# A change to a kernel

A Trainium2 kernel in Tile. Each change is traced through the code before it is run; then its result is given, and at the end why.

## The inputs

From the reference program:

~~~python
D_MODEL = 1024
BATCH = 1
SEQ = 1024
DEPTH = 1
FOX_HEAD_DIM = 64
FOX_HEADS = (D_MODEL // 2) // FOX_HEAD_DIM
FOX_WIDTH = FOX_HEADS * FOX_HEAD_DIM
RET_HEAD_DIM = 128
RET_HEADS = (D_MODEL - FOX_WIDTH) // RET_HEAD_DIM
RET_WIDTH = RET_HEADS * RET_HEAD_DIM
MIX_WIDTH = FOX_WIDTH + RET_WIDTH
D_FF = 256 * int(math.ceil(8 * D_MODEL / 3 / 256))
CONV_WIDTH = 3
Q_BLOCK = 128
RET_CHUNK = 128
ROPE_BASE = 10000.0
LN_EPS = 1e-5
GN_EPS = 1e-6
ALPHA = (2 * DEPTH) ** 0.25
BETA = (8 * DEPTH) ** -0.25
IN_SIZES = [FOX_WIDTH, FOX_WIDTH, FOX_WIDTH, FOX_HEADS,
            RET_WIDTH, RET_WIDTH, RET_WIDTH, RET_WIDTH]
IN_COLS = sum(IN_SIZES)
IN_SPLITS = [int(v) for v in np.cumsum(IN_SIZES)[:-1]]
kernel_name = "fox_retnet_hymba_deepnorm_adaln_layer"
_drawn_inputs = setup_inputs
def setup_inputs(seed: int = 0) -> dict:
    key = jax.random.key(seed)
    ks = jax.random.split(key, 16)
    f32 = jnp.float32
    x = jax.random.normal(ks[0], (BATCH, SEQ, D_MODEL), f32)
    c = jax.random.normal(ks[1], (BATCH, D_MODEL), f32)
    w_ada = jax.random.normal(ks[2], (DEPTH, D_MODEL, 6 * D_MODEL), f32) * D_MODEL ** -0.5
    b_ada = 0.01 * jax.random.normal(ks[3], (DEPTH, 6 * D_MODEL), f32)
    col_scale = np.ones((IN_COLS,), np.float32)
    fv0 = 2 * FOX_WIDTH
    col_scale[fv0:fv0 + FOX_WIDTH] = BETA
    rv0 = 3 * FOX_WIDTH + FOX_HEADS + 2 * RET_WIDTH
    col_scale[rv0:rv0 + RET_WIDTH] = BETA
    w_in = (jax.random.normal(ks[4], (DEPTH, D_MODEL, IN_COLS), f32)
            * D_MODEL ** -0.5 * jnp.asarray(col_scale))
    b_f = 2.0 + 0.1 * jax.random.normal(ks[5], (DEPTH, FOX_HEADS), f32)
    w_out = jax.random.normal(ks[6], (DEPTH, MIX_WIDTH, D_MODEL), f32) * MIX_WIDTH ** -0.5 * BETA
    ln1_g = 1.0 + 0.02 * jax.random.normal(ks[7], (DEPTH, D_MODEL), f32)
    ln1_b = 0.02 * jax.random.normal(ks[8], (DEPTH, D_MODEL), f32)
    w_up = jax.random.normal(ks[9], (DEPTH, D_MODEL, 2 * D_FF), f32) * D_MODEL ** -0.5 * BETA
    conv_w = jax.random.normal(ks[10], (DEPTH, CONV_WIDTH, 2 * D_FF), f32) * CONV_WIDTH ** -0.5
    conv_b = 0.02 * jax.random.normal(ks[11], (DEPTH, 2 * D_FF), f32)
    w_down = jax.random.normal(ks[12], (DEPTH, D_FF, D_MODEL), f32) * D_FF ** -0.5 * BETA
    ln2_g = 1.0 + 0.02 * jax.random.normal(ks[13], (DEPTH, D_MODEL), f32)
    ln2_b = 0.02 * jax.random.normal(ks[14], (DEPTH, D_MODEL), f32)
    return {"x": x, "c": c, "w_ada": w_ada, "b_ada": b_ada, "w_in": w_in,
            "b_f": b_f, "w_out": w_out, "ln1_g": ln1_g, "ln1_b": ln1_b,
            "w_up": w_up, "conv_w": conv_w, "conv_b": conv_b, "w_down": w_down,
            "ln2_g": ln2_g, "ln2_b": ln2_b}
def setup_inputs(seed=0):
    import zlib
    import numpy as np
    out = dict(_drawn_inputs(seed))
    spreads = {}
    factors = {'b_ada': 8.0,
     'b_f': 64.0,
     'ln1_g': 7.872,
     'ln1_b': 8.283,
     'conv_b': 8.0,
     'ln2_g': 7.517,
     'ln2_b': 7.871}
    for name, (base, spread) in spreads.items():
        noise = np.random.default_rng([zlib.crc32(name.encode()), seed]).standard_normal(out[name].shape)
        drawn = base * np.exp(spread * noise) if base else spread * noise
        out[name] = __import__('jax').numpy.asarray(drawn.astype(out[name].dtype))
    for name, factor in factors.items():
        out[name] = (out[name] * factor).astype(out[name].dtype)
    return out
~~~

## The kernel

This version passes the check below.

~~~python
from contextlib import ExitStack
import concourse.bass as bass
import concourse.tile as tile
from concourse import mybir
from concourse.masks import make_identity
from concourse._compat import with_exitstack
F32 = mybir.dt.float32
F32R = mybir.dt.float32r
BF16 = mybir.dt.bfloat16
I32 = mybir.dt.int32
AF = mybir.ActivationFunctionType
ALU = mybir.AluOpType
P = 128
S = 1024
D = 1024
NT = S // P
ND = D // P
FH = 8
RH = 4
DFF = 2816
NFF = DFF // P
ALPHA = 2.0 ** 0.25
LN_EPS = 1e-5
GN_EPS = 1e-6
BIG = 1e30
@with_exitstack
def kernel_body(
    ctx: ExitStack,
    tc: tile.TileContext,
    x: bass.AP,
    xT: bass.AP,
    cT: bass.AP,
    ada1: bass.AP,
    ada2: bass.AP,
    b_cols: bass.AP,
    b_rows: bass.AP,
    w_ret: bass.AP,
    w_v: bass.AP,
    b_f: bass.AP,
    w_qk: bass.AP,
    w_out: bass.AP,
    ln1_cols: bass.AP,
    ln_rows: bass.AP,
    w_up: bass.AP,
    conv: bass.AP,
    w_down: bass.AP,
    trig: bass.AP,
    decay: bass.AP,
    rcols: bass.AP,
    out: bass.AP,
):
    nc = tc.nc
    PS = bass.MemoryType.PSUM
    cp = ctx.enter_context(tc.tile_pool(name="cp", bufs=1))
    sp = ctx.enter_context(tc.tile_pool(name="sp", bufs=1))
    dp = ctx.enter_context(tc.tile_pool(name="dp", bufs=1, space=bass.MemoryType.DRAM))
    NB = {"H": 16, "VM": 10, "R": 3, "X": 16, "S": 2, "T": 4}
    def slot(tag, shape, dtype, name):
        return sp.tile(shape, dtype, tag=tag, bufs=NB[tag], name=name)
    def tmp(shape, dtype, name):
        return sp.tile(shape, dtype, tag="T", bufs=4, name=name)
    def small(shape, name):
        return sp.tile(shape, F32, tag="s", bufs=24, name=name)
    def f(ap):
        return ap.bitcast(F32)
    ident = cp.tile([P, P], F32, tag="ident", name="ident")
    make_identity(nc, ident)
    identb = cp.tile([P, P], BF16, tag="identb", name="identb")
    nc.vector.tensor_copy(identb, ident)
    ones = cp.tile([P, P], F32, tag="ones", name="ones")
    nc.vector.memset(ones, 1.0)
    maskb = cp.tile([P, P], BF16, tag="maskb", name="maskb")
    nc.gpsimd.memset(maskb, 0.0)
    nc.gpsimd.affine_select(
        out=maskb, in_=maskb, pattern=[[-1, P]], compare_op=ALU.is_ge,
        fill=BIG, base=0, channel_multiplier=1,
    )
    tri = cp.tile([P, P], F32, tag="tri", name="tri")
    nc.gpsimd.memset(tri, 1.0)
    nc.gpsimd.affine_select(
        out=tri, in_=tri, pattern=[[1, P]], compare_op=ALU.is_ge,
        fill=0.0, base=0, channel_multiplier=-1,
    )
    cs = cp.tile([P, ND], F32, tag="cs", name="cs")
    nc.sync.dma_start(cs, cT)
    bcol = cp.tile([P, 4, ND], F32, tag="bcol", name="bcol")
    nc.sync.dma_start(bcol, b_cols)
    cse = small([P, ND], "cse")
    nc.scalar.activation(cse, cs, AF.Exp, scale=-1.0)
    nc.vector.tensor_scalar(out=cse, in0=cse, scalar1=1.0, scalar2=None, op0=ALU.add)
    nc.vector.reciprocal(cse, cse)
    nc.vector.tensor_tensor(out=cs, in0=cs, in1=cse, op=ALU.mult)
    for i in (0, 2):
        nc.vector.tensor_scalar(
            out=bcol[:, i, :], in0=bcol[:, i, :], scalar1=1.0, scalar2=None, op0=ALU.add
        )
    mod2 = cp.tile([P, 2, ND], F32, tag="mod2", name="mod2")
    g_row = cp.tile([P, D], F32, tag="g_row", name="g_row")
    def rsqrt(y, t, n, name):
        nc.vector.tensor_scalar(
            out=y.bitcast(I32), in0=t.bitcast(I32), scalar1=-0.5,
            scalar2=float(0x5F3759DF), op0=ALU.mult, op1=ALU.add,
        )
        w = small([P, n], f"w{name}")
        for _ in range(3):
            if n == 1:
                nc.vector.scalar_tensor_tensor(
                    out=w, in0=y, scalar=t, in1=y, op0=ALU.mult, op1=ALU.mult
                )
            else:
                nc.vector.tensor_tensor(out=w, in0=y, in1=y, op=ALU.mult)
                nc.vector.tensor_tensor(out=w, in0=w, in1=t, op=ALU.mult)
            nc.vector.tensor_scalar(
                out=w, in0=w, scalar1=-0.5, scalar2=1.5, op0=ALU.mult, op1=ALU.add
            )
            nc.vector.tensor_tensor(out=y, in0=y, in1=w, op=ALU.mult)
    ps = ctx.enter_context(tc.tile_pool(name="ps", bufs=1, space=PS))
    def bank2(name):
        return ps.tile([P, 1024], F32, tag="A", bufs=2, name=name)
    def bank(name):
        return ps.tile([P, 512], F32, tag="B", bufs=4, name=name)
    def bcast_rows(src, n):
        return bass.AP(tensor=src.tensor, offset=src.offset, ap=[[0, P], [1, n]])
    gates = dp.tile([2, D], F32, tag="gates", name="gates")
    def mod_part(m, k, st):
        if k == 0:
            st["acc"] = slot("VM", [P, D], F32, f"macc{m}")
        acc = st["acc"]
        a = st["a"]
        if k == 0:
            nc.vector.tensor_scalar(
                out=acc, in0=a, scalar1=cs[:, 0:1], scalar2=None, op0=ALU.mult
            )
        else:
            nc.vector.scalar_tensor_tensor(
                out=acc, in0=a, scalar=cs[:, k:k + 1], in1=acc,
                op0=ALU.mult, op1=ALU.add,
            )
    def mod_end(m, acc):
        if m < 2:
            pt = bank(f"mc{m}")
            for j in range(ND):
                nc.tensor.matmul(
                    pt[:, j:j + 1], acc[:, j * P:(j + 1) * P], ones[:, 0:1],
                    start=True, stop=True,
                )
            nc.vector.tensor_tensor(
                out=mod2[:, m, :], in0=pt[:, :ND], in1=bcol[:, 2 + m, :], op=ALU.add
            )
            return
        row = slot("R", [1, D], F32, f"grow{m}")
        nc.sync.dma_start(row, b_rows[m - 2:m - 1, :])
        for n in range(2):
            sl = slice(n * 512, (n + 1) * 512)
            pt = bank(f"mr{m}_{n}")
            nc.tensor.matmul(pt[0:1, :], ones[:, 0:1], acc[:, sl], start=True, stop=True)
            nc.vector.tensor_tensor(
                out=row[:, sl], in0=row[:, sl], in1=pt[0:1, :], op=ALU.add
            )
        nc.sync.dma_start(gates[m - 2:m - 1, :], row)
    hhi, hlo = [], []
    def ret_w(h, j, raw):
        tag = "X" if h % 2 == 0 else "VM"
        w = slot(tag, [P, 2, 512], F32R, f"wr{h}_{j}")
        nc.scalar.copy(w[:, 0, :], raw)
        nc.gpsimd.tensor_tensor(
            out=w[:, 1, :], in0=raw, in1=f(w[:, 0, :]), op=ALU.subtract
        )
        return w
    def three(pt, ahi, alo, whi, wlo, start, stop):
        nc.tensor.matmul(pt, ahi, whi, start=start, stop=False)
        nc.tensor.matmul(pt, ahi, wlo, start=False, stop=False)
        nc.tensor.matmul(pt, alo, whi, start=False, stop=stop)
    fa = [bank2(f"fa{i}") for i in range(2)]
    first = [fa[0][:, :512], fa[0][:, 512:], fa[1][:, :512], fa[1][:, 512:]]
    first += [bank(f"fb{i}") for i in range(3)]
    w0 = []
    mod1 = cp.tile([P, ND, 2], F32, tag="mod1", name="mod1")
    def h_slice(j):
        a = [slot("VM", [P, 4, 256], F32, f"ada1_{j}_{k}") for k in range(2)]
        for k in range(2):
            nc.sync.dma_start(a[k], ada1[j, :, 4 * k:4 * k + 4, :])
        xt = slot("X", [P, S], F32, f"xt{j}")
        nc.sync.dma_start(xt, xT[j * P:(j + 1) * P, :])
        raw = slot("R", [P, 512], F32, f"wrr0_{j}")
        nc.sync.dma_start(raw, w_ret[0, :, j, :])
        acc = tmp([P, 256], F32, f"acc1_{j}")
        for k in range(ND):
            src = a[k // 4][:, k % 4, :]
            if k == 0:
                nc.vector.tensor_scalar(
                    out=acc, in0=src, scalar1=cs[:, 0:1], scalar2=None, op0=ALU.mult
                )
            else:
                nc.vector.scalar_tensor_tensor(
                    out=acc, in0=src, scalar=cs[:, k:k + 1], in1=acc,
                    op0=ALU.mult, op1=ALU.add,
                )
        return acc, xt, raw
    def h_mod(j, acc, xt, raw):
        pt = bank(f"m1_{j}")
        for i in range(2):
            nc.tensor.matmul(
                pt[:, i:i + 1], acc[:, i * P:(i + 1) * P], ones[:, 0:1],
                start=True, stop=True,
            )
            nc.scalar.activation(
                mod1[:, j, i:i + 1], pt[:, i:i + 1], AF.Identity, bias=bcol[:, i, j:j + 1]
            )
        nc.scalar.activation(
            xt, xt, AF.Identity, scale=mod1[:, j, 0:1], bias=mod1[:, j, 1:2]
        )
        hi = slot("H", [P, S], F32R, f"hhi{j}")
        lo = slot("H", [P, S], F32R, f"hlo{j}")
        nc.scalar.copy(hi, xt)
        nc.gpsimd.tensor_tensor(out=lo, in0=xt, in1=f(hi), op=ALU.subtract)
        hhi.append(hi)
        hlo.append(lo)
        w0.append(ret_w(0, j, raw))
    hs = [h_slice(0), h_slice(1)]
    h_mod(0, *hs[0])
    for j in range(ND):
        if j + 2 < ND:
            hs.append(h_slice(j + 2))
        hi, lo = hhi[j], hlo[j]
        for c in range(7):
            if c == 3 and j + 1 < ND:
                h_mod(j + 1, *hs[j + 1])
            t = hi[:, c * P:(c + 1) * P]
            nc.tensor.matmul(first[c], t, w0[j][:, 0, :], start=(j == 0), stop=False)
            nc.tensor.matmul(first[c], t, w0[j][:, 1, :], start=False, stop=False)
        for c in range(7):
            nc.tensor.matmul(first[c], lo[:, c * P:(c + 1) * P], w0[j][:, 0, :],
                             start=False, stop=(j == ND - 1))
    tr = slot("S", [P, 2, NT, 64], F32, "trig")
    nc.sync.dma_start(tr, trig)
    dec = slot("S", [P, RH, P], F32, "dec")
    nc.sync.dma_start(dec, decay)
    rc = cp.tile([P, 3, RH], F32, tag="rc", name="rc")
    nc.sync.dma_start(rc, rcols)
    mixR = dp.tile([RH, P, S], F32, tag="mixR", name="mixR")
    def ret_load(h, j, ws):
        raw = slot("R", [P, 2, 512], F32, f"wrr{h}_{j}")
        nc.sync.dma_start(raw, w_ret[h, :, j:j + 2, :])
        ws.append(ret_w(h, j, raw[:, 0, :]))
        ws.append(ret_w(h, j + 1, raw[:, 1, :]))
    def ret_proj(h, c, ws, part, pt):
        if part == 0:
            pt = bank2(f"rp{h}_{c}")[:, :512]
        for j in range(4 * part, 4 * part + 4):
            three(pt, hhi[j][:, c * P:(c + 1) * P], hlo[j][:, c * P:(c + 1) * P],
                  ws[j][:, 0, :], ws[j][:, 1, :], j == 0, j == ND - 1)
        return pt
    def ret_evac(h, c, pt, st):
        row = st["st"][c // 2][:, c % 2, :]
        nc.scalar.copy(row, pt)
        qk = row[:, 0:256].rearrange("p (a b d) -> p a b d", a=2, b=2)
        cos = tr[:, 0, c, :]
        sb = tr[:, 1, c, :].unsqueeze(1).to_broadcast([P, 2, 64])
        t2 = tmp([P, 2, 2, 64], F32, f"rt{h}_{c}")
        nc.gpsimd.tensor_tensor(out=t2[:, :, 0, :], in0=qk[:, :, 1, :], in1=sb, op=ALU.mult)
        nc.gpsimd.tensor_tensor(out=t2[:, :, 1, :], in0=qk[:, :, 0, :], in1=sb, op=ALU.mult)
        nc.vector.tensor_tensor(
            out=qk, in0=qk, in1=cos.unsqueeze(1).unsqueeze(1).to_broadcast([P, 2, 2, 64]),
            op=ALU.mult,
        )
        nc.vector.tensor_tensor(
            out=qk[:, :, 0, :], in0=qk[:, :, 0, :], in1=t2[:, :, 0, :], op=ALU.subtract
        )
        nc.vector.tensor_tensor(
            out=qk[:, :, 1, :], in0=qk[:, :, 1, :], in1=t2[:, :, 1, :], op=ALU.add
        )
    def ret_a(h, c, st):
        row = st["st"][c // 2][:, c % 2, :]
        pq = bank(f"pq{h}_{c}")
        nc.tensor.transpose(pq[:, 0:128], row[:, 0:P], ident)
        nc.tensor.transpose(pq[:, 128:256], row[:, P:2 * P], ident)
        qkT = tmp([P, 256], F32, f"qkT{h}_{c}")
        nc.scalar.copy(qkT, pq[:, 0:256])
        st["qkT", c] = qkT
        if c < NT - 1:
            kz = sp.tile([P, P], F32, tag="kz", bufs=1, name=f"kz{h}_{c}")
            nc.vector.tensor_scalar(
                out=kz, in0=row[:, P:2 * P], scalar1=rc[:, 0, h:h + 1], scalar2=None,
                op0=ALU.mult,
            )
            st["kz"] = kz
    def ret_b(h, c, st):
        row = st["st"][c // 2][:, c % 2, :]
        qkT, v = st["qkT", c], row[:, 2 * P:3 * P]
        pS = bank(f"pS{h}_{c}")
        nc.tensor.matmul(pS[:, 0:128], qkT[:, 128:256], qkT[:, 0:128], start=True, stop=True)
        if c < NT - 1:
            nc.tensor.matmul(pS[:, 128:256], st["kz"], v, start=True, stop=True)
        sT = sp.tile([P, P], F32, tag="sT", bufs=1, name=f"sT{h}_{c}")
        nc.vector.tensor_tensor(out=sT, in0=pS[:, 0:128], in1=dec[:, h, :], op=ALU.mult)
        st["sT"] = sT
        if c < NT - 1:
            R = sp.tile([P, P], F32, tag="Rs", bufs=2, name=f"R{h}_{c}")
            if c == 0:
                nc.vector.tensor_copy(R, pS[:, 128:256])
            else:
                nc.vector.scalar_tensor_tensor(
                    out=R, in0=st["R"][-1], scalar=rc[:, 1, h:h + 1], in1=pS[:, 128:256],
                    op0=ALU.mult, op1=ALU.add,
                )
            st["R"].append(R)
    def ret_c(h, c, st):
        row = st["st"][c // 2][:, c % 2, :]
        q, k, v, g = (row[:, i * P:(i + 1) * P] for i in range(4))
        po = bank(f"po{h}_{c}")
        nc.tensor.matmul(po[:, 0:128], st["sT"], v, start=True, stop=(c == 0))
        if c > 0:
            nc.tensor.matmul(
                po[:, 0:128], st["qkT", c][:, 0:128], st["R"][c - 1], start=False, stop=True
            )
        bs = small([P, 6], f"bs{h}_{c}")
        nc.vector.bn_stats(out=bs, in_=po[:, 0:128])
        nc.scalar.copy(q, po[:, 0:128])
        nc.vector.bn_aggr(out=st["mv"][:, c, :], in_=bs)
        nc.scalar.activation(k, g, AF.Exp, scale=-1.0)
        nc.vector.tensor_scalar(out=k, in0=k, scalar1=1.0, scalar2=None, op0=ALU.add)
        nc.vector.reciprocal(k, k)
        nc.vector.tensor_tensor(out=g, in0=g, in1=k, op=ALU.mult)
    def ret_norm(h, st):
        t = small([P, NT], f"gt{h}")
        nc.vector.tensor_scalar(
            out=t, in0=st["mv"][:, :, 1], scalar1=rc[:, 2, h:h + 1], scalar2=None,
            op0=ALU.mult,
        )
        nc.vector.tensor_scalar(
            out=t, in0=t, scalar1=rc[:, 2, h:h + 1], scalar2=GN_EPS,
            op0=ALU.mult, op1=ALU.add,
        )
        r = small([P, NT], f"gr{h}")
        rsqrt(r, t, NT, f"g{h}")
        nc.vector.tensor_scalar(
            out=r, in0=r, scalar1=rc[:, 2, h:h + 1], scalar2=None, op0=ALU.mult
        )
        for c in range(NT):
            row = st["st"][c // 2][:, c % 2, :]
            o, g = row[:, 0:P], row[:, 3 * P:4 * P]
            nc.vector.tensor_scalar(
                out=o, in0=o, scalar1=st["mv"][:, c, 0:1], scalar2=r[:, c:c + 1],
                op0=ALU.subtract, op1=ALU.mult,
            )
            nc.gpsimd.tensor_tensor(out=o, in0=o, in1=g, op=ALU.mult)
    def ret_out(h, st):
        for half in range(2):
            pt = bank(f"py{h}_{half}")
            for i in range(4):
                c = half * 4 + i
                nc.tensor.transpose(
                    pt[:, i * P:(i + 1) * P], st["st"][c // 2][:, c % 2, 0:P], ident
                )
            for q in range(2):
                yt = tmp([P, 256], F32, f"yt{h}_{half}_{q}")
                nc.scalar.copy(yt, pt[:, q * 256:(q + 1) * 256])
                s0 = half * 512 + q * 256
                nc.sync.dma_start(mixR[h, :, s0:s0 + 256], yt)
    wv = []
    def v_load(j):
        raw = slot("R", [P, 2, 520], F32, f"wvr{j}")
        nc.sync.dma_start(raw, w_v[:, j:j + 2, :])
        for i in range(2):
            w = slot("X", [P, 2, 520], F32R, f"wv{j + i}")
            nc.scalar.copy(w[:, 0, :], raw[:, i, :])
            nc.gpsimd.tensor_tensor(
                out=w[:, 1, :], in0=raw[:, i, :], in1=f(w[:, 0, :]), op=ALU.subtract
            )
            wv.append(w)
    sts = []
    def ret_state(h):
        sts.append({
            "st": [slot("X", [P, 2, 512], F32, f"rst{h}_{i}") for i in range(4)],
            "mv": sp.tile([P, NT, 2], F32, tag="mv", bufs=2, name=f"mv{h}"),
            "R": [],
        })
    mst = {}
    items = []
    for n in range(RH * NT):
        items.append((n, ret_a, n))
        if n > 0:
            items.append((n, ret_c, n - 1))
            if n % NT == 0:
                items.append((n, ret_norm, n - 1))
            if n % NT == 2:
                items.append((n, ret_out, n - 3))
        items.append((n, ret_b, n))
    last = RH * NT - 1
    items += [(last, ret_c, last), (last, ret_norm, last), (last + 5, ret_out, last)]
    items = [t for t in items if t[2] >= 0]
    def emit(m, count):
        if items and m - items[0][0] >= 2:
            count += 2
        while count > 0 and items and items[0][0] <= m:
            _, fn, n = items.pop(0)
            h, c = divmod(n, NT)
            if fn in (ret_norm, ret_out):
                fn(h, sts[h])
            else:
                fn(h, c, sts[h])
                count -= 1
    def mod_load(n):
        m, k = divmod(n, ND)
        if m < 4:
            mst["next"] = slot("R", [P, D], F32, f"ada2_{m}_{k}")
            nc.sync.dma_start(mst["next"], ada2[m, k])
    def mod_piece(n):
        m, k = divmod(n, ND)
        if m < 4:
            mst["a"] = mst["next"]
            mod_load(n + 1)
            mod_part(m, k, mst)
            if k == ND - 1:
                mod_end(m, mst["acc"])
    ret_state(0)
    for c in range(7):
        ret_evac(0, c, first[c], sts[0])
    ws, nws = w0, []
    for j in range(0, ND, 2):
        ret_load(1, j, nws)
    mod_load(0)
    for m in range(NT - 1, RH * NT):
        h, c = divmod(m, NT)
        if c == 0:
            ret_state(h)
            ws, nws = nws, []
        pt = ret_proj(h, c, ws, 0, None)
        emit(m - 1, 2)
        ret_proj(h, c, ws, 1, pt)
        ret_evac(h, c, pt, sts[h])
        emit(m - 1, 1)
        if m >= NT:
            mod_piece(m - NT)
        if h > 0 and 3 <= c < 7:
            if h < RH - 1:
                ret_load(h + 1, 2 * (c - 3), nws)
            else:
                v_load(2 * (c - 3))
    def fox_w(h):
        raw = slot("R", [P, ND, P], F32, f"wqkr{h}")
        nc.sync.dma_start(raw, w_qk[h])
        whi = slot("X", [P, ND, P], F32R, f"wqh{h}")
        wlo = slot("X", [P, ND, P], F32R, f"wql{h}")
        nc.scalar.copy(whi, raw)
        nc.gpsimd.tensor_tensor(out=wlo, in0=raw, in1=f(whi), op=ALU.subtract)
        return whi, wlo
    bfb = cp.tile([P, FH], F32, tag="bfb", name="bfb")
    nc.sync.dma_start(bfb, bcast_rows(b_f, FH))
    L = cp.tile([P, NT, FH], F32, tag="L", name="L")
    V2 = [slot("VM", [P, NT, P], F32R, f"V2_{h}") for h in range(FH)]
    cum_d = dp.tile([64, P], F32, tag="cum_d", name="cum_d")
    def v_proj(c, n):
        n0, n1 = (0, 256) if n == 0 else (256, 520)
        pt = bank2(f"vp{c}_{n}") if c % 2 else bank(f"vp{c}_{n}")
        for j in range(ND):
            three(pt[:, :n1 - n0], hhi[j][:, c * P:(c + 1) * P],
                  hlo[j][:, c * P:(c + 1) * P],
                  wv[j][:, 0, n0:n1], wv[j][:, 1, n0:n1], j == 0, j == ND - 1)
        if n == 1:
            nc.vector.tensor_tensor(
                out=L[:, c, :], in0=pt[:, 256:264], in1=bfb, op=ALU.add
            )
        for i in range(4):
            h = 4 * n + i
            a, b = (0, 64) if h % 2 == 0 else (64, 0)
            nc.scalar.copy(V2[h][:, c, a:a + 64], pt[:, i * 64:(i + 1) * 64])
            nc.vector.tensor_tensor(
                out=V2[h][:, c, b:b + 64], in0=pt[:, i * 64:(i + 1) * 64],
                in1=f(V2[h][:, c, a:a + 64]), op=ALU.subtract,
            )
    def lt(name):
        return sp.tile([P, NT, FH], F32, tag="lt", bufs=4, name=name)
    def log_forget():
        e = lt("le")
        nc.scalar.activation(e, L, AF.Abs)
        nc.scalar.activation(e, e, AF.Exp, scale=-1.0)
        z = lt("lz")
        nc.vector.tensor_scalar(out=z, in0=e, scalar1=2.0, scalar2=None, op0=ALU.add)
        nc.vector.reciprocal(z, z)
        nc.vector.tensor_tensor(out=z, in0=z, in1=e, op=ALU.mult)
        z2 = lt("lz2")
        nc.vector.tensor_tensor(out=z2, in0=z, in1=z, op=ALU.mult)
        nc.vector.tensor_scalar(
            out=e, in0=z2, scalar1=1.0 / 17.0, scalar2=1.0 / 15.0, op0=ALU.mult, op1=ALU.add
        )
        for k in (13, 11, 9, 7, 5, 3, 1):
            nc.vector.tensor_tensor(out=e, in0=e, in1=z2, op=ALU.mult)
            nc.vector.tensor_scalar(
                out=e, in0=e, scalar1=1.0 / k, scalar2=None, op0=ALU.add
            )
        nc.vector.scalar_tensor_tensor(
            out=e, in0=e, scalar=2.0, in1=z, op0=ALU.mult, op1=ALU.mult
        )
        nc.vector.tensor_scalar(out=L, in0=L, scalar1=0.0, scalar2=None, op0=ALU.min)
        nc.vector.tensor_tensor(out=L, in0=L, in1=e, op=ALU.subtract)
        Lp = lt("lp")
        nc.vector.memset(Lp[:, 0, :], 0.0)
        for c in range(1, NT):
            nc.vector.tensor_tensor(
                out=Lp[:, c, :], in0=Lp[:, c - 1, :], in1=L[:, c - 1, :], op=ALU.add
            )
        return Lp
    def cum_forget(Lp):
        pc = bank("pcum")
        nc.tensor.matmul(pc[:, :64], tri, L.rearrange("p c h -> p (c h)"),
                         start=True, stop=False)
        nc.tensor.matmul(pc[:, :64], ones, Lp.rearrange("p c h -> p (c h)"),
                         start=False, stop=True)
        cum = lt("cum")
        cumr = cum.rearrange("p c h -> p (c h)").rearrange("p (h c) -> p h c", h=FH)
        nc.vector.tensor_copy(cumr, pc[:, :64].rearrange("p (c h) -> p h c", h=FH))
        return cum
    def cum_store(cum):
        pc = bank("pcumT")
        nc.tensor.transpose(pc[:64, :P], cum.rearrange("p c h -> p (c h)"), ident)
        cumT = tmp([64, P], F32, "cumT")
        nc.vector.tensor_copy(cumT, pc[:64, :P])
        nc.sync.dma_start(cum_d, cumT)
    for q in range(2 * NT):
        n, c = 1 - q // NT, q % NT
        v_proj(c, n)
        emit(RH * NT + q, 2)
        if q % 2 == 0:
            mod_piece(RH * NT - NT + q // 2)
        if q == 3:
            w = fox_w(0)
        if q == 9:
            Lp = log_forget()
        if q == 11:
            cum = cum_forget(Lp)
            nw = fox_w(1)
        if q == 12:
            cum_store(cum)
    mixF = {}
    def fox_alloc(h):
        t = {n: slot("X", [P, S], F32R, f"{n}{h}") for n in ("qh", "ql", "ks")}
        t["nb"] = slot("X", [P, S], F32, f"nb{h}")
        nc.sync.dma_start(t["nb"], bass.AP(
            tensor=cum_d.tensor, offset=cum_d.offset + h * S, ap=[[0, P], [1, S]]))
        return t
    def fox_proj(h, w, T, t, part):
        whi, wlo = w
        qh, ql, ks = T["qh"], T["ql"], T["ks"]
        sl = slice(t * 512, (t + 1) * 512)
        if part == 0:
            T["pt"] = bank(f"qk{h}_{t}")
        pt = T["pt"]
        for j in (2 * part, 2 * part + 1):
            nc.tensor.matmul(pt, whi[:, j, :], hhi[j][:, sl], start=(j == 0), stop=False)
            nc.tensor.matmul(pt, whi[:, j, :], hlo[j][:, sl], start=False, stop=False)
            nc.tensor.matmul(
                pt, wlo[:, j, :], hhi[j][:, sl], start=False, stop=(j == ND - 1)
            )
        if part == 3:
            nc.scalar.activation(qh[:64, sl], pt[:64], AF.Copy, scale=-0.125)
            nc.vector.scalar_tensor_tensor(
                out=ql[:64, sl], in0=pt[:64], scalar=-0.125, in1=f(qh[:64, sl]),
                op0=ALU.mult, op1=ALU.subtract,
            )
            nc.scalar.copy(ks[:64, sl], pt[64:])
            nc.vector.tensor_tensor(
                out=ks[64:, sl], in0=pt[64:], in1=f(ks[:64, sl]), op=ALU.subtract
            )
            nc.scalar.copy(qh[64:, sl], f(qh[:64, sl]))
            nc.vector.tensor_copy(ql[64:, sl], f(ql[:64, sl]))
    def fox_scores(h, i, T):
        qh, ql, ks, nb = T["qh"], T["ql"], T["ks"], T["nb"]
        span = (i + 1) * P
        if (h * NT + i) % 3 == 2 and h < FH - 1:
            Ssb = slot("R", [P, S], F32, f"S{h}_{i}")
        else:
            Ssb = slot("S", [P, S], F32, f"S{h}_{i}")
        cuts = [(0, min(max(span, 256), 512))]
        if span > 512:
            cuts.append((512, max(span, 768)))
        mn = small([P, 1], f"mn{h}_{i}")
        qs = slice(i * P, (i + 1) * P)
        pt = bank2(f"ps{h}_{i}")
        for k0, k1 in cuts:
            last = k0 <= i * P < k1
            nc.tensor.matmul(pt[:, k0:k1], qh[:, qs], ks[:, k0:k1], start=True, stop=False)
            nc.tensor.matmul(pt[:, k0:k1], ql[:, qs], ks[:, k0:k1],
                             start=False, stop=not last)
            if last:
                nc.tensor.matmul(pt[:, i * P:(i + 1) * P], identb, maskb,
                                 start=False, stop=True)
        nc.vector.tensor_tensor_reduce(
            out=Ssb[:, :span], in0=pt[:, :span], in1=nb[:, :span], scale=1.0, scalar=3e38,
            op0=ALU.add, op1=ALU.min, accum_out=mn,
        )
        den = small([P, 1], f"dn{h}_{i}")
        nc.scalar.activation(
            Ssb[:, :span], Ssb[:, :span], AF.Exp, scale=-1.0, bias=mn, accum_out=den,
        )
        nc.vector.reciprocal(den, den)
        nc.gpsimd.tensor_tensor(
            out=Ssb[:, :span], in0=Ssb[:, :span], in1=den.to_broadcast([P, span]),
            op=ALU.mult,
        )
        return Ssb
    PT = {}
    def fox_turn(h, i, Ssb):
        g, qo = divmod(i, 2)
        nkb = 2 * g + 2
        if qo == 0:
            PT[h, g] = [[slot("X", [P, 4, 256], F32R, f"pt{h}_{g}_{t}_{u}") for u in range(2)]
                        for t in range((nkb + 3) // 4)]
            for u in range(2):
                nc.gpsimd.memset(
                    f(PT[h, g][(nkb - 1) // 4][u][:, (nkb - 1) % 4, 0:128]), 0.0)
        for t in range((i + 4) // 4):
            kbs = range(4 * t, min(4 * t + 4, i + 1))
            n = len(kbs)
            pt = bank(f"pt{h}_{i}_{t}")
            for kb in kbs:
                nc.tensor.transpose(
                    pt[:, (kb % 4) * P:(kb % 4 + 1) * P], Ssb[:, kb * P:(kb + 1) * P], ident
                )
            src = pt[:, :n * P].rearrange("p (k q) -> p k q", q=P)
            dh = PT[h, g][t][0][:, :n, qo * P:(qo + 1) * P]
            dl = PT[h, g][t][1][:, :n, qo * P:(qo + 1) * P]
            nc.scalar.copy(dh, src)
            nc.vector.tensor_tensor(out=dl, in0=src, in1=f(dh), op=ALU.subtract)
    def fox_pv(h, g):
        odd = h % 2
        nkb = 2 * g + 2
        pts = PT.pop((h, g))
        pv = bank(f"pv{h}_{g}")
        for kb in range(nkb):
            for u in range(2):
                nc.tensor.matmul(
                    pv[:, :256], V2[h][:, kb, :], pts[kb // 4][u][:, kb % 4, :],
                    start=(kb == 0 and u == 0), stop=(kb == nkb - 1 and u == 1),
                )
        a, b = (0, 64) if not odd else (64, 0)
        dst = mixF[h // 4, g // 2][a:a + 64, (h // 2) % 2, (g % 2) * 256:(g % 2) * 256 + 256]
        nc.scalar.copy(dst, pv[b:b + 64, :256])
        nc.vector.tensor_tensor(out=dst, in0=pv[a:a + 64, :256], in1=dst, op=ALU.add)
    lnc = cp.tile([P, 2, ND], F32, tag="lnc", name="lnc")
    nc.sync.dma_start(lnc, ln1_cols)
    AB = cp.tile([P, 2, ND], F32, tag="AB", name="AB")
    nc.vector.tensor_tensor(out=AB, in0=lnc, in1=mod2[:, 0:1, :].to_broadcast([P, 2, ND]),
                            op=ALU.mult)
    nc.vector.tensor_tensor(out=AB[:, 1, :], in0=AB[:, 1, :], in1=mod2[:, 1, :], op=ALU.add)
    def ln_stats(acc, nm):
        bs = small([P, 2, 6], f"lbs{nm}")
        for n in range(2):
            nc.vector.bn_stats(out=bs[:, n, :], in_=acc[:, n * 512:(n + 1) * 512])
        mv = small([P, 2], f"lmv{nm}")
        nc.vector.bn_aggr(out=mv, in_=bs)
        t = small([P, 1], f"lt{nm}")
        nc.vector.tensor_scalar(out=t, in0=mv[:, 1:2], scalar1=LN_EPS, scalar2=None, op0=ALU.add)
        r = small([P, 1], f"lr{nm}")
        rsqrt(r, t, 1, f"l{nm}")
        return mv[:, 0:1], r
    def layer_norm_(acc, nm):
        mu, r = ln_stats(acc, nm)
        nb_ = small([P, 1], f"lnb{nm}")
        nc.vector.scalar_tensor_tensor(
            out=nb_, in0=mu, scalar=-1.0, in1=r, op0=ALU.mult, op1=ALU.mult
        )
        nc.scalar.activation(acc, acc, AF.Identity, scale=r, bias=nb_)
    accs = []
    h2 = {}
    lrow = {}
    def residual(i):
        if i % 4 == 0:
            for k in range(2):
                lrow[k] = slot("X" if i == 0 else "H", [P, D], F32, f"lrow{k}_{i}")
                nc.sync.dma_start(lrow[k], bcast_rows(ln_rows[k], D))
                nc.scalar.activation(lrow[k], lrow[k], AF.Copy, scale=ALPHA)
        nc.gpsimd.tensor_tensor(out=accs[i], in0=accs[i], in1=lrow[0], op=ALU.mult)
        nc.gpsimd.tensor_tensor(out=accs[i], in0=accs[i], in1=lrow[1], op=ALU.add)
    def h2_tiles(i):
        half, q0 = i // 4, (i % 4) * P
        acc = accs[i]
        if i % 4 == 0:
            for jp in range(4):
                for u in range(2):
                    h2[jp, half, u] = slot("X", [P, 2, 512], F32R, f"h2_{jp}_{half}_{u}")
        for q in range(2):
            pt = bank(f"nT{i}_{q}")
            for b in range(4):
                j = 4 * q + b
                nc.tensor.transpose(pt[:, b * P:(b + 1) * P], acc[:, j * P:(j + 1) * P], ident)
            for jp in range(2 * q, 2 * q + 2):
                t_ = tmp([P, 2, P], F32, f"hf{i}_{jp}")
                for b in range(2):
                    j = 2 * jp + b
                    nc.scalar.activation(
                        t_[:, b, :], pt[:, (j % 4) * P:(j % 4 + 1) * P], AF.Identity,
                        scale=AB[:, 0, j:j + 1], bias=AB[:, 1, j:j + 1],
                    )
                dh = h2[jp, half, 0][:, :, q0:q0 + P]
                nc.vector.tensor_copy(dh, t_)
                nc.vector.tensor_tensor(
                    out=h2[jp, half, 1][:, :, q0:q0 + P], in0=t_, in1=f(dh), op=ALU.subtract
                )
    wo, wraw = {}, {}
    WO = (4, 5, 6, 7, 0, 1, 2, 3)
    def wo_load(m):
        wraw[m] = slot("X", [P, D], F32, f"wor{m}")
        nc.sync.dma_start(wraw[m], w_out[m * P:(m + 1) * P, :])
    def wo_split(m):
        raw = wraw[m]
        hi = slot("H", [P, D], F32R, f"woh{m}")
        lo = slot("H", [P, D], F32R, f"wol{m}")
        nc.scalar.copy(hi, raw)
        eng = nc.gpsimd if m % 2 == 0 else nc.vector
        eng.tensor_tensor(out=lo, in0=raw, in1=f(hi), op=ALU.subtract)
        wo[m] = (hi, lo)
    sos, mxs, ops = {}, {}, {}
    def op_load(i):
        acc = slot("VM", [P, D], F32, f"acc{i}")
        nc.sync.dma_start(acc, x[i * P:(i + 1) * P, :])
        accs.append(acc)
        so = slot("S", [P, S], F32, f"so{i}")
        sos[i] = so
        nc.sync.dma_start(
            so[:, 0:512].rearrange("p (h s) -> p h s", h=RH),
            mixR[:, :, i * P:(i + 1) * P].rearrange("h d s -> d h s"),
        )
    def op_split(i, m4):
        half, q0 = i // 4, (i % 4) * P
        s_ = slot("R", [P, 2, 4, P], F32R, f"mxs{i}_{m4}")
        for k in range(2):
            if m4 == 0:
                src = mixF[k, half][:, :, q0:q0 + P]
            else:
                src = sos[i][:, 256 * k:256 * k + 256].rearrange("p (h s) -> p h s", h=2)
            nc.scalar.copy(s_[:, 0, 2 * k:2 * k + 2, :], src)
            nc.vector.tensor_tensor(
                out=s_[:, 1, 2 * k:2 * k + 2, :], in0=src,
                in1=f(s_[:, 0, 2 * k:2 * k + 2, :]), op=ALU.subtract,
            )
        mxs[i, m4] = s_
    def op_mm(i, m4):
        if m4 == 1:
            ops[i] = bank2(f"op{i}")
        s_ = mxs[i, m4]
        for n in range(2):
            sl = slice(n * 512, (n + 1) * 512)
            for m in range(4 * m4, 4 * m4 + 4):
                three(ops[i][:, sl], s_[:, 0, m % 4, :], s_[:, 1, m % 4, :],
                      wo[m][0][:, sl], wo[m][1][:, sl], m == 4, m == 3)
    def op_end(i):
        acc, t_ = accs[i], sos[i][:, 512:1024]
        for n in range(2):
            sl = slice(n * 512, (n + 1) * 512)
            nc.vector.tensor_tensor(out=t_, in0=ops[i][:, sl], in1=g_row[:, sl], op=ALU.mult)
            nc.vector.scalar_tensor_tensor(
                out=acc[:, sl], in0=acc[:, sl], scalar=ALPHA, in1=t_,
                op0=ALU.mult, op1=ALU.add,
            )
        layer_norm_(acc, f"a{i}")
    LAG = 2
    T = {0: fox_alloc(0)}
    for t in range(2):
        for part in range(4):
            fox_proj(0, w, T[0], t, part)
    Sb = {}
    for s_ in range(FH * NT + LAG + 1):
        h, i = divmod(s_, NT)
        if h < FH:
            if i == 0:
                if h % 4 == 0:
                    for half in range(2):
                        mixF[h // 4, half] = slot("VM", [P, 2, 512], F32, f"mixF{h // 4}_{half}")
                w = nw
                if h + 1 < FH:
                    T[h + 1] = fox_alloc(h + 1)
            Sb[s_] = fox_scores(h, i, T[h])
            if i == NT - 1 and h + 2 < FH:
                nw = fox_w(h + 2)
        r = s_ - LAG - 1
        if r >= 0 and r % 2 == 1:
            fox_pv(r // NT, (r % NT) // 2)
        r = s_ - LAG
        if 0 <= r < FH * NT:
            fox_turn(r // NT, r % NT, Sb.pop(r))
        if h + 1 < FH:
            fox_proj(h + 1, w, T[h + 1], i // 4, i % 4)
        elif h == FH - 1:
            if i == 0:
                for m in WO:
                    wo_load(m)
                nc.sync.dma_start(g_row, bcast_rows(gates[0], D))
            wo_split(WO[i])
            if i == 6:
                for q in range(2):
                    op_load(q)
                    op_split(q, 1)
        elif s_ == FH * NT:
            for q in range(2):
                op_mm(q, 1)
    for i in range(NT):
        op_split(i, 0)
        op_mm(i, 0)
        op_end(i)
        if i + 2 < NT:
            op_load(i + 2)
            op_split(i + 2, 1)
        if 1 <= i < NT - 1:
            op_mm(i + 1, 1)
        if i > 0:
            h2_tiles(i - 1)
            if i - 1 < 4:
                residual(i - 1)
    def up_w(m, tag="R"):
        raw = slot(tag, [P, ND, P], F32, f"wur{m}")
        nc.sync.dma_start(raw, w_up[m])
        hi = slot("H", [P, ND, P], F32R, f"wuh{m}")
        lo = slot("H", [P, ND, P], F32R, f"wul{m}")
        nc.scalar.copy(hi, raw)
        nc.vector.tensor_tensor(out=lo, in0=raw, in1=f(hi), op=ALU.subtract)
        return hi, lo
    cw = cp.tile([P, 2 * NFF, 4], F32, tag="cw", name="cw")
    nc.sync.dma_start(cw, conv)
    def up_half(m, w, pt, t):
        whi, wlo = w
        o = pt[:, t * 512:(t + 1) * 512]
        for j in range(ND):
            hh = h2[j // 2, t, 0][:, j % 2, :]
            hl = h2[j // 2, t, 1][:, j % 2, :]
            nc.tensor.matmul(o, whi[:, j, :], hh, start=(j == 0), stop=False)
            nc.tensor.matmul(o, whi[:, j, :], hl, start=False, stop=False)
            nc.tensor.matmul(o, wlo[:, j, :], hh, start=False, stop=(j == ND - 1))
    def conv3(m, pt):
        y = slot("VM" if m < NFF else "S", [P, S], F32, f"y{m}")
        nc.scalar.activation(y, pt, AF.Identity, scale=cw[:, m, 2:3], bias=cw[:, m, 3:4])
        nc.vector.scalar_tensor_tensor(
            out=y[:, 1:], in0=pt[:, :S - 1], scalar=cw[:, m, 1:2], in1=y[:, 1:],
            op0=ALU.mult, op1=ALU.add,
        )
        nc.vector.scalar_tensor_tensor(
            out=y[:, 2:], in0=pt[:, :S - 2], scalar=cw[:, m, 0:1], in1=y[:, 2:],
            op0=ALU.mult, op1=ALU.add,
        )
        return y
    def up(ff):
        ys = []
        for u in range(2):
            m = u * NFF + ff
            pt = bank2(f"up{m}")
            for t in range(2):
                up_half(m, uw[ff][u], pt, t)
            ys.append(conv3(m, pt))
        return ys
    def geglu(ff, ya, yb):
        nc.scalar.activation(ya, ya, AF.Gelu)
        nc.vector.tensor_tensor(out=ya, in0=ya, in1=yb, op=ALU.mult)
        gh = slot("H", [P, S], F32R, f"gh{ff}")
        gl = slot("H", [P, S], F32R, f"gl{ff}")
        nc.scalar.copy(gh, ya)
        nc.vector.tensor_tensor(out=gl, in0=ya, in1=f(gh), op=ALU.subtract)
        gs[ff] = (gh, gl)
    def down_w(ff):
        tag = "X" if ff >= NFF - 3 else "H"
        raw = slot("R", [P, D], F32, f"wdr{ff}")
        nc.sync.dma_start(raw, w_down[ff * P:(ff + 1) * P, :])
        nc.gpsimd.tensor_tensor(out=raw, in0=raw, in1=g_row, op=ALU.mult)
        hi = slot(tag, [P, D], F32R, f"wdh{ff}")
        lo = slot(tag, [P, D], F32R, f"wdl{ff}")
        nc.scalar.copy(hi, raw)
        nc.vector.tensor_tensor(out=lo, in0=raw, in1=f(hi), op=ALU.subtract)
        wd[ff] = (hi, lo)
    def down_tile(i, ffs, sums=None):
        for n in range(2):
            sl = slice(n * 512, (n + 1) * 512)
            pt = bank(f"dn{i}_{n}_{ffs[0]}")
            for q, ff in enumerate(ffs):
                gh, gl = gs[ff]
                three(pt, gh[:, i * P:(i + 1) * P], gl[:, i * P:(i + 1) * P],
                      wd[ff][0][:, sl], wd[ff][1][:, sl], q == 0, q == len(ffs) - 1)
            if sums is None:
                nc.vector.tensor_tensor(
                    out=accs[i][:, sl], in0=accs[i][:, sl], in1=pt, op=ALU.add
                )
            else:
                nc.vector.tensor_tensor_reduce(
                    out=accs[i][:, sl], in0=accs[i][:, sl], in1=pt, scale=1.0,
                    scalar=(0.0 if n == 0 else sums[:, 0:1]), op0=ALU.add, op1=ALU.add,
                    accum_out=sums[:, n:n + 1],
                )
    def finish1(i):
        nmu = small([P, 1], f"fm{i}")
        nc.vector.tensor_scalar(
            out=nmu, in0=fin[i][:, 1:2], scalar1=-1.0 / D, scalar2=None, op0=ALU.mult
        )
        sq = slot("S", [P, D], F32, f"fsq{i}")
        ss = small([P, 1], f"fs{i}")
        nc.scalar.activation(sq, accs[i], AF.Square, bias=nmu, accum_out=ss)
        nc.scalar.activation(ss, ss, AF.Sqrt, scale=1.0 / D, bias=epsc)
        fin[i] = (nmu, ss)
    def finish2(i):
        nmu, r = fin[i]
        nc.vector.reciprocal(r, r)
        nc.vector.tensor_tensor(out=nmu, in0=nmu, in1=r, op=ALU.mult)
        nc.scalar.activation(accs[i], accs[i], AF.Identity, scale=r, bias=nmu)
        eng = nc.gpsimd if i < NT - 1 else nc.vector
        eng.tensor_tensor(out=accs[i], in0=accs[i], in1=fr[0], op=ALU.mult)
    def finish3(i):
        nc.vector.tensor_tensor(out=accs[i], in0=accs[i], in1=fr[1], op=ALU.add)
        nc.sync.dma_start(out[i * P:(i + 1) * P, :], accs[i])
    gs, wd, fr = {}, {}, []
    uw = {0: (up_w(0), up_w(NFF, "S"))}
    p0 = [bank2(f"up{m}") for m in (0, NFF)]
    for u in range(2):
        up_half(u * NFF, uw[0][u], p0[u], 0)
    h2_tiles(NT - 1)
    nc.sync.dma_start(g_row, bcast_rows(gates[1], D))
    for u in range(2):
        up_half(u * NFF, uw[0][u], p0[u], 1)
    y0 = [conv3(u * NFF, p0[u]) for u in range(2)]
    def up_w2(ff):
        if ff < NFF:
            uw[ff] = (up_w(ff), up_w(NFF + ff))
    up_w2(1)
    geglu(0, *y0)
    for i in range(4, NT):
        residual(i)
    down_w(0)
    def up_step(ff):
        ys = up(ff)
        up_w2(ff + 1)
        geglu(ff, *ys)
    chunks = [[0]] + [[a, a + 1] for a in range(1, NFF - 3, 2)] + [[NFF - 3, NFF - 2, NFF - 1]]
    for ci, ffs in enumerate(chunks[:-1]):
        nxt = chunks[ci + 1]
        for ff in ffs[1:]:
            up_step(ff)
        up_step(nxt[0])
        if len(nxt) == 3:
            up_step(nxt[1])
            up_step(nxt[2])
        for i in range(NT):
            down_tile(i, ffs)
        for ff in nxt:
            down_w(ff)
    for k in range(2):
        r_ = slot("H", [P, D], F32, f"frow{k}")
        nc.sync.dma_start(r_, bcast_rows(ln_rows[2 + k], D))
        fr.append(r_)
    epsc = cp.tile([P, 1], F32, tag="epsc", name="epsc")
    nc.vector.memset(epsc, LN_EPS)
    fin = {}
    for i in range(NT + 2):
        if i < NT:
            fin[i] = small([P, 2], f"fsum{i}")
            down_tile(i, chunks[-1], fin[i])
            finish1(i)
        if 0 <= i - 1 < NT:
            finish2(i - 1)
        if i >= 2:
            finish3(i - 2)
def _tables():
    import numpy as np
    f32 = np.float32
    pos = np.arange(S, dtype=f32)
    inv = np.power(f32(10000.0), -np.arange(0, P, 2, dtype=f32) / f32(P)).astype(f32)
    ang = pos[:, None] * inv[None, :]
    t = np.stack([np.cos(ang), np.sin(ang)]).astype(f32)
    trig = t.reshape(2, NT, P, 64).transpose(2, 0, 1, 3)
    h = np.arange(RH, dtype=np.float64)
    lg = np.log1p(-np.exp2(-5.0 - h))
    i = np.arange(P, dtype=np.float64)
    sc = P ** -0.5
    m = np.exp(-(i[:, None] + 1.0) * lg[None, :]) * sc
    dec = np.where(i[:, None, None] <= i[None, None, :], m[:, :, None], 0.0)
    zeta = np.exp((P - 1.0 - i)[:, None] * lg[None, :]) * sc
    gch = np.broadcast_to(np.exp(P * lg)[None, :], (P, RH))
    xi = np.exp((i + 1.0)[:, None] * lg[None, :])
    rc = np.stack([zeta, gch, xi], axis=1)
    return trig.astype(f32), dec.astype(f32), rc.astype(f32)
def kernel(**inputs):
    import numpy as np
    import concourse.bacc as _bacc
    from concourse.bass_utils import run_bass_kernel_spmd as _run
    a = {k: np.asarray(v) for k, v in inputs.items()}
    x = a["x"][0]
    w_ada = a["w_ada"][0].reshape(ND, P, 6, D)
    b_ada = a["b_ada"][0].reshape(6, D)
    w_in = a["w_in"][0]
    cols = b_ada.reshape(6, ND, P).transpose(2, 0, 1)
    trig, dec, rc = _tables()
    sc_sh = w_ada[:, :, [1, 0], :].reshape(ND, P, 2, ND, P)
    qk = np.stack([w_in[:, 0:512].reshape(D, FH, 64), w_in[:, 512:1024].reshape(D, FH, 64)], axis=2)
    r4 = np.stack([w_in[:, 1544 + 512 * k:2056 + 512 * k].reshape(D, RH, P) for k in range(4)], axis=2)
    arrs = {
        "x": x,
        "xT": x.T,
        "cT": a["c"][0].reshape(ND, P).T,
        "ada1": sc_sh.transpose(3, 1, 0, 2, 4).reshape(ND, P, ND, 256),
        "ada2": w_ada[:, :, [4, 3, 2, 5], :].transpose(2, 0, 1, 3),
        "b_cols": cols[:, [1, 0, 4, 3], :],
        "b_rows": b_ada[[2, 5]],
        "w_ret": r4.reshape(ND, P, RH, 512).transpose(2, 1, 0, 3),
        "w_v": w_in[:, 1024:1544].reshape(ND, P, 520).transpose(1, 0, 2),
        "b_f": a["b_f"][0],
        "w_qk": qk.reshape(ND, P, FH, P).transpose(2, 1, 0, 3),
        "w_out": a["w_out"][0],
        "ln1_cols": np.stack([a["ln1_g"][0], a["ln1_b"][0]]).reshape(2, ND, P).transpose(2, 0, 1),
        "ln_rows": np.stack([a["ln1_g"][0], a["ln1_b"][0], a["ln2_g"][0], a["ln2_b"][0]]),
        "w_up": a["w_up"][0].reshape(ND, P, 2 * NFF, P).transpose(2, 1, 0, 3),
        "conv": np.concatenate([a["conv_w"][0], a["conv_b"]]).reshape(4, 2 * NFF, P).transpose(2, 1, 0),
        "w_down": a["w_down"][0],
        "trig": trig,
        "decay": dec,
        "rcols": rc,
    }
    nc = _bacc.Bacc("TRN2", target_bir_lowering=False, num_devices=1)
    arrays, args = {}, []
    for name, v in arrs.items():
        v = np.ascontiguousarray(v)
        arrays[f"in_{name}_dram"] = v
        args.append(nc.dram_tensor(f"in_{name}_dram", v.shape, mybir.dt.from_np(v.dtype), kind="ExternalInput").ap())
    args.append(nc.dram_tensor("out_0_dram", (S, D), F32, kind="ExternalOutput").ap())
    with tile.TileContext(nc) as tc:
        kernel_body(tc, *args)
    r = _run(nc, [arrays], core_ids=[0])
    return r.results[0]["out_0_dram"].reshape(1, S, D)
~~~

## The check

Each version is built for the chip and then run in the instruction-level simulator with its race detector on. The run must end, and the outputs must be finite and agree with the reference within bounds. A version can fail by a data race, a semaphore race, a deadlock, NaN or inf, wrong values, a read of memory that it has not written, or a refusal by the build. The simulator fills memory that was never written with NaN and refuses most reads of bytes that still belong to an earlier tile. Tile gives a tile its slot at its first write; tiles of one tag take their slots in the order in which the code first writes them, while other ready work may be reordered; a deadlock over slots is found when the kernel is built.

## Change 1, to the kernel above

~~~diff
--- before.py
+++ after.py
@@ -217,15 +217,16 @@
         hhi.append(hi)
         hlo.append(lo)
         w0.append(ret_w(0, j, raw))
-    hs = [h_slice(0), h_slice(1)]
+    hs = [h_slice(0), h_slice(1), h_slice(2)]
     h_mod(0, *hs[0])
+    h_mod(1, *hs[1])
     for j in range(ND):
-        if j + 2 < ND:
-            hs.append(h_slice(j + 2))
+        if j + 3 < ND:
+            hs.append(h_slice(j + 3))
         hi, lo = hhi[j], hlo[j]
         for c in range(7):
-            if c == 3 and j + 1 < ND:
-                h_mod(j + 1, *hs[j + 1])
+            if c == 3 and j + 2 < ND:
+                h_mod(j + 2, *hs[j + 2])
             t = hi[:, c * P:(c + 1) * P]
             nc.tensor.matmul(first[c], t, w0[j][:, 0, :], start=(j == 0), stop=False)
             nc.tensor.matmul(first[c], t, w0[j][:, 1, :], start=False, stop=False)
@@ -757,9 +758,8 @@
         layer_norm_(acc, f"a{i}")
     LAG = 2
     T = {0: fox_alloc(0)}
-    for t in range(2):
-        for part in range(4):
-            fox_proj(0, w, T[0], t, part)
+    for part in range(4):
+        fox_proj(0, w, T[0], 0, part)
     Sb = {}
     for s_ in range(FH * NT + LAG + 1):
         h, i = divmod(s_, NT)
@@ -768,11 +768,12 @@
                 if h % 4 == 0:
                     for half in range(2):
                         mixF[h // 4, half] = slot("VM", [P, 2, 512], F32, f"mixF{h // 4}_{half}")
+            if i == 4:
                 w = nw
                 if h + 1 < FH:
                     T[h + 1] = fox_alloc(h + 1)
             Sb[s_] = fox_scores(h, i, T[h])
-            if i == NT - 1 and h + 2 < FH:
+            if i == 3 and h + 2 < FH:
                 nw = fox_w(h + 2)
         r = s_ - LAG - 1
         if r >= 0 and r % 2 == 1:
@@ -780,28 +781,34 @@
         r = s_ - LAG
         if 0 <= r < FH * NT:
             fox_turn(r // NT, r % NT, Sb.pop(r))
-        if h + 1 < FH:
-            fox_proj(h + 1, w, T[h + 1], i // 4, i % 4)
-        elif h == FH - 1:
-            if i == 0:
-                for m in WO:
-                    wo_load(m)
-                nc.sync.dma_start(g_row, bcast_rows(gates[0], D))
-            wo_split(WO[i])
-            if i == 6:
-                for q in range(2):
-                    op_load(q)
-                    op_split(q, 1)
-        elif s_ == FH * NT:
+        if h < FH and i < 4:
+            fox_proj(h, w, T[h], 1, i)
+        elif h + 1 < FH:
+            fox_proj(h + 1, w, T[h + 1], 0, i - 4)
+        if h == FH - 1 and i == 0:
             for q in range(2):
-                op_mm(q, 1)
+                op_load(q)
+                op_split(q, 1)
+            for m in WO:
+                wo_load(m)
+            nc.sync.dma_start(g_row, bcast_rows(gates[0], D))
+        if h == FH - 1 and i >= 4:
+            wo_split(WO[i - 4])
+        if s_ == FH * NT:
+            op_mm(0, 1)
+        if s_ == FH * NT + 1:
+            op_mm(1, 1)
+            for m in WO[4:]:
+                wo_split(m)
+            op_split(0, 0)
     for i in range(NT):
-        op_split(i, 0)
         op_mm(i, 0)
-        op_end(i)
+        if i + 1 < NT:
+            op_split(i + 1, 0)
         if i + 2 < NT:
             op_load(i + 2)
             op_split(i + 2, 1)
+        op_end(i)
         if 1 <= i < NT - 1:
             op_mm(i + 1, 1)
         if i > 0:
~~~

### Trace

**Step 1. The hunks, in order.**
- Hunk 1 issues three `h_slice` calls and two `h_mod` calls before the loop, and in the loop moves them to `j+3` and `j+2`. It touches tags VM(10), X(16), R(3), T(4), H(16) and banks B(4).
- Hunk 2 projects only half t=0 of head 0 before the fox loop.
- Hunk 3 moves `w = nw` and `fox_alloc(h+1)` from i==0 to i==4, and `nw = fox_w(h+2)` from i==7 to i==3. This concerns tag X, and R for raw weights.
- Hunk 4 projects t=1 of head h at i=0..3, then t=0 of head h+1 at i=4..7. `op_load`/`op_split(q,1)` move from i==6 to i==0 of h=7 (tags VM, S, R). Four `wo_split` calls run at i=4..7 and four after s_=65, and `op_split(0,0)` moves to s_=65. `op_mm(0,1)` is at s_=64 and `op_mm(1,1)` at s_=65.
- In the output loop, `op_split(i+1,0)` and the load for i+2 now come before `op_end(i)`.

**Step 2. Hunk 1: do the slots suffice?**
R holds raw 0, 1 and 2. In trip j=0 `h_slice(3)` needs raw 0's slot, whose readers in `ret_w(0,0)` are already issued by `h_mod(0)`. In trip j=3, slice 6 is added while mods 0..4 are issued, so raws 5 and 6 are live. In trip j=4, slice 7 is the last one. VM holds two tiles per slice, six at most. T holds acc for up to three slices of four. X holds at most eight `w0` tiles plus a few `xt`.

**Step 3. Hunk 1: banks B.**
The first writes run m1_0, m1_1, m1_2 (c==3 of j=0), then fb0, fb1, fb2 (c=4..6), then m1_3. With four slots, fb1 takes the slot of m1_0, which is free once `mod1[:, 0, 1:2]` is written. m1_3 takes the one slot that the three fb tiles leave, and later m1 tiles reuse it. Trip j reads `hhi[j]` and `w0[j]`. Both lists get entry j+1 in the preceding trips at the latest, and entries 0 and 1 exist beforehand. Mod 7 is issued at j=5. This hunk closes.

**Step 4. Do scores read an unwritten half?**
`fox_scores(h,i)` for i≤3 has span ≤512, so its only cut ends at 512 or earlier, and `qs` ends at 512. All of that belongs to t=0. At i=3 the call `fox_proj(h, w, T[h], 1, 3)` runs part 3, which writes columns 512:1024. At i=4 the scores read `ks` 512:768, which are written by then. At i=7, `fox_proj(h+1,...,0,3)` finishes the next head's first half. No unwritten read appears.

**Step 5. Which weights does `w` name?**
Before the loop `w = fox_w(0)` and `nw = fox_w(1)`. At s_=3 the line `if i == 3 and h + 2 < FH: nw = fox_w(h + 2)` replaces `nw` with `fox_w(2)`. At s_=4, `w = nw` therefore takes head 2's weights, and `fox_proj(h + 1, w, T[h + 1], 0, i - 4)` projects head 1 with them. The same `w` serves head 1's t=1 at s_=8..11.
- h=1: i=3 sets `fox_w(3)`, and head 2 uses it.
- h=5: i=3 sets `fox_w(7)`, and head 6 uses it.
- h=6: there is no load, so head 7 uses `fox_w(7)`, which is right.

Heads 1 to 6 would get a neighbour's q and k. Their values would be finite but wrong, if the program is built and runs.

**Step 6. X slots in the fox loop.**
At h, i=4 the live tiles are T[h] (4), T[h+1] (4), `w` (2) and PT for g=0 (2). At i=7 or just after, PT is 4, giving 14 of 16. At i=3 the new `fox_w` adds two while the old `w` is still in use and T[h+1] does not exist yet. This fits.

**Step 7. VM slots with the early `op_load`.**
At s_=56, the V2 tiles of heads 0..5 have no reader left to come. V2_6, V2_7, four mixF and two acc tiles make eight of ten. This closes.

**Step 8. S slots with the early `op_load`: can head 7's scores still get one?**
NB gives S two slots. `fox_scores` picks R only under `(h * NT + i) % 3 == 2 and h < FH - 1`, so every score tile of head 7 has tag S. `op_load(q)` does `so = slot("S", [P, S], F32, f"so{i}")` and writes it by DMA at once.

The first writes of tag S around there are:
- s_=55: S6_7 (55 % 3 = 1, so tag S)
- s_=56: S7_0, then so0, then so1
- s_=57: S7_1

S6_7 is last read by `fox_turn(6,7)` at s_=57, and S7_0 by `fox_turn(7,0)` at s_=58. Neither read needs S7_1, so so0 and so1 can take the two slots. S7_1 then needs so0 or so1 to be released.

**Step 9. What releases so0?**
Its last access is in `op_end(0)`: `t_ = sos[i][:, 512:1024]`, written and read around `ops[i][:, sl]`. That product needs `op_mm(0,0)`, which reads `mxs[0,0]`. `op_split(0,0)` fills `mxs[0,0]` from `mixF[1, 0][:, :, 0:128]`. Head 7 contributes to those columns through `fox_pv(7,0)`, which reads the PT tiles of g=0 for both query halves. The second half comes from `fox_turn(7,1)`, which transposes S7_1.

So S7_1 waits for so0, which waits for `op_end(0)`, `fox_pv(7,0)`, `fox_turn(7,1)` and then S7_1 itself. so1 is no way out, because `op_end(1)` also needs `mixF[1,0]` columns 128:256 from the same `fox_pv(7,0)`.

**Step 10. Could reordering break the cycle, as it must where loads sit at i==6?**
With the load at s_=62, only S7_7 comes after so0. `op_end(0)` needs only g=0 of head 7, from S7_0 and S7_1, so pulling that work ahead frees so0. Its LayerNorm statistics come after the last use of so0 and do not block it. With the load at s_=56 every link is a data dependency or the tag's first-write order, so no order of ready work helps.

Tag A confirms it: ps7_1 and ps7_2 take both slots. Each is evacuated only by the reduce into S7_1 or S7_2, and op0 is first written after ps7_7.

**Step 11. Remaining places.**
R holds `mxs[0,1]` and `mxs[1,1]` from s_=56, leaving one slot for `mxs[0,0]`. In the output loop `op_split(1,0)` follows `op_mm(0,0)`, which frees slots. `op_load(i+2)` ahead of `op_end(i)` makes so2 want so0's slot, and `op_end(0)` does not depend on so2. `op_mm(0,0)` has all eight `wo` splits issued before it. Nothing there adds a cycle.

**Step 12. Weighing.**
Two faults stand. The wrong weights for heads 1 to 6 would show only in a finished run. The slot cycle on tag S is met on every schedule, and while the kernel is built, so it comes first. The forecast is a deadlock over the two S slots between so0/so1 and S7_1.

Verdict before the run: it deadlocks (chance of passing: 2 in 100).

### Result

The version deadlocked.

~~~text
DeadlockException: Deadlock detected!
Tile ps7_3_5590 (needed by I-5591, InstMatmult from kernel.py::584) is waiting for a slot of tag 'A' of pool 'ps' (bufs=2); all of that tag's slots are held by ps7_1_5515, ps7_2_5546.
Tile S7_1_5513 (needed by I-5519, InstCustomDveAnt from kernel.py::590) is waiting for a slot of tag 'S' of pool 'sp' (bufs=2); all of that tag's slots are held by so0_5480, so1_5489.
Tile mxs1_0_5910 (needed by I-5911, InstTensorCopy from kernel.py::734) is waiting for a slot of tag 'R' of pool 'sp' (bufs=3); all of that tag's slots are held by mxs0_0_5862, mxs0_1_5482, mxs1_1_5491.
Tile acc5_6235 (needed by I-6236, InstDMACopy from kernel.py::718) is waiting for a slot of tag 'VM' of pool 'sp' (bufs=10); all of that tag's slots are held by V2_7_2522, acc0_5478, acc1_5487, acc2_5915, acc3_5979, acc4_6114, mixF0_0_3304, mixF0_1_3305, mixF1_0_4491, mixF1_1_4492.
If the tiles on a line above must be live at the same time, raise bufs= for their tag or give some of them another tag.
  line 1027, in kernel: with tile.TileContext(nc) as tc:
~~~

## Trying a fix

Steps 8 and 9 found it: so0_5480 and so1_5489 hold both S slots, S7_1_5513 waits, and ps7_1_5515, ps7_2_5546 block tag A. `op_load` must follow S7_7. Step 5's early `fox_w(h + 2)` also needs mending: it must follow `w = nw`.

~~~diff
--- before.py
+++ after.py
@@ -774,5 +774,5 @@
                     T[h + 1] = fox_alloc(h + 1)
             Sb[s_] = fox_scores(h, i, T[h])
-            if i == 3 and h + 2 < FH:
+            if i == NT - 1 and h + 2 < FH:
                 nw = fox_w(h + 2)
         r = s_ - LAG - 1
@@ -787,7 +787,4 @@
             fox_proj(h + 1, w, T[h + 1], 0, i - 4)
         if h == FH - 1 and i == 0:
-            for q in range(2):
-                op_load(q)
-                op_split(q, 1)
             for m in WO:
                 wo_load(m)
@@ -795,4 +792,8 @@
         if h == FH - 1 and i >= 4:
             wo_split(WO[i - 4])
+        if h == FH - 1 and i == NT - 1:
+            for q in range(2):
+                op_load(q)
+                op_split(q, 1)
         if s_ == FH * NT:
             op_mm(0, 1)
~~~

At s_=63 S7_7 precedes so0 and so1, which wait only for fox_turn(7,6) and fox_turn(7,7). At i=7 `w` already names head h+1's weights. The main risk is tag X: T[7], w, PT and eight wor tiles want 18 of 16 at s_=56, but fox_pv(6,3) frees four without a new X tile. Loading weights at i=7 peaks at 16. A pass is likely. Chance of passing: 91 in 100.

The patched version passed the check.

The run confirms that both faults are gone for the check; it was not run on a chip. The patch cures the slot cycle by order of first writes. "`op_load` must follow S7_7" is too strong: the starting kernel passes with it at `i == 6`, before S7_7. Given up are both early loads: `op_load` now comes later than before the change, and `fox_w` is back at `NT - 1`.

## Why change 1 failed

The deciding rule is the check's own: tiles of one tag are first written in the order of the code, and a tile without a free slot waits for a release. If the release of every holder depends on the waiter, no order of ready work helps. Before the change, S7_7 was the only score tile first written after so0 and so1, and `op_end(0)` needs nothing from it.

The second fault follows plain Python name binding: `w = nw` takes whatever `nw` names at that moment.

On a chip. The build stops while the instructions are being ordered, so no program exists and nothing reaches a chip.

The trace in hindsight. The forecast was right. Steps 8 and 9 decided it, and step 10 showed why the position before the change, at s_=62, escapes.

One detail of step 1 is wrong: the last four `wo_split` calls run inside the trip s_=65, not after it. Step 6 leaves out the eight `wo_load` tiles of s_=56, where tag X is asked for 18 slots; the wait ends when `fox_pv(6, 3)` frees four.

Step 5's second fault is real in the code, but its effect on the values was never run, since the build stopped first. The patched version moves that load behind the hand-over. It keeps hunk 1 and the split projection of steps 2 to 4, so its pass is in line with those steps, though no run tested either alone.

To carry over. When a tile's first write is moved earlier, list the later first writes of its tag and check whether the tile's last access, a read or a write, depends on any of them, through other tiles and tags too. If it does, the tag needs another slot that is released without that later tile. When a hand-over such as `w = nw` moves, check that the next overwrite of `nw` still comes after it.
